# A change to a kernel

A Trainium2 kernel in Tile. Each change is traced through the code before it is run; then its result is given, and at the end why.

## The inputs

From the reference program:

~~~python
D_MODEL = 2048
BATCH = 1
SEQ = 256
DEPTH = 1
MLSTM_WIDTH = D_MODEL // 2
MLSTM_HEADS = 4
MLSTM_V_DIM = MLSTM_WIDTH // MLSTM_HEADS
MLSTM_QK_DIM = MLSTM_V_DIM // 2
MLSTM_CHUNK = 64
CONV_WIDTH = 4
S5_WIDTH = D_MODEL - MLSTM_WIDTH
S5_GROUP = 16
S5_GROUPS = S5_WIDTH // S5_GROUP
S5_STATE = 64
DT_MIN = 1e-3
DT_MAX = 1e-1
D_MIX = MLSTM_WIDTH + S5_WIDTH
QK_COLS = 2 * MLSTM_HEADS * MLSTM_QK_DIM
V_COLS = MLSTM_HEADS * MLSTM_V_DIM
O_COLS = MLSTM_WIDTH
GATE_COLS = MLSTM_HEADS
IN_COLS = QK_COLS + V_COLS + O_COLS + 2 * GATE_COLS + S5_WIDTH
D_FF = ((8 * D_MODEL // 3 + 255) // 256) * 256
EPS = 1e-6
kernel_name = "macaron_mlstm_s5_hybrid"
~~~

The reference program's inputs, by name, type and shape:

~~~text
x: float32 [1, 256, 2048]
ffn1_norm: float32 [1, 2048]
ffn1_w1: float32 [1, 2048, 5632]
ffn1_w3: float32 [1, 2048, 5632]
ffn1_w2: float32 [1, 5632, 2048]
mix_norm: float32 [1, 2048]
w_in: float32 [1, 2048, 4104]
conv_w: float32 [1, 4, 1024]
conv_b: float32 [1, 1024]
b_i: float32 [1, 4]
b_f: float32 [1, 4]
mlstm_norm: float32 [1, 1024]
lam_re: float32 [1, 64, 64]
lam_im: float32 [1, 64, 64]
log_dt: float32 [1, 64]
b_re: float32 [1, 64, 64, 16]
b_im: float32 [1, 64, 64, 16]
c_re: float32 [1, 64, 16, 64]
c_im: float32 [1, 64, 16, 64]
d_skip: float32 [1, 64, 16]
w_glu: float32 [1, 1024, 1024]
b_glu: float32 [1, 1024]
w_out: float32 [1, 2048, 2048]
ffn2_norm: float32 [1, 2048]
ffn2_w1: float32 [1, 2048, 5632]
ffn2_w3: float32 [1, 2048, 5632]
ffn2_w2: float32 [1, 5632, 2048]
final_norm: float32 [2048]
~~~

## The kernel

This version passes the check below. Parts that the changes do not touch are left out, as marked.

~~~python
from contextlib import ExitStack
import concourse.bass as bass
import concourse.tile as tile
from concourse import mybir
from concourse._compat import with_exitstack
from concourse.masks import make_identity
F32 = mybir.dt.float32
F32R = mybir.dt.float32r
AF = mybir.ActivationFunctionType
ALU = mybir.AluOpType
AX = mybir.AxisListType
PSUM = bass.MemoryType.PSUM
DRAM = bass.MemoryType.DRAM
P = 128
S = 256
TT = S // P
D = 2048
DFF = 5632
KD = D // P
NC = 512
KK = 2
FCH = DFF // NC
HALVES = (6, 5)
H = 4
DV = 256
L = 64
NCK = S // L
QK0, V0, O0, U0 = 0, 1024, 2048, 3080
GATE0 = 3072
GW = 36
NPAIR = 32
NJ = 8
HC = S // 2
EPS = 1e-6
S5_RATE = 0.69
AHEAD = 2
WIDE = 1088
WARM = 7
MAGIC = 12582912.0
LOG2E = 1.4426950408889634
LN2_HI, LN2_LO = 0.693359375, -2.12194440054690583e-4
INV2PI = 0.15915494309189535
TWO_PI = 6.283185307179586476925286766559
def _two_pi_parts():
    import math
    parts, rest = [], TWO_PI
    for bits in (8, 8, 8):
        e = math.floor(math.log2(abs(rest)))
        step = 2.0 ** (e - bits + 1)
        part = math.trunc(rest / step) * step
        parts.append(part)
        rest -= part
    parts.append(rest + 2.4492935982947064e-16)
    return parts
class _Layer:
    def __init__(self, ctx, tc, a, out):
        self.ctx, self.tc, self.nc, self.a, self.out = ctx, tc, tc.nc, a, out
        self.hooks = []
        self.bg = []
        self.rate = 1
        self.credit = 0
        self.steps = self.plan()
        self.ahead = []
    def pool(self, name, bufs=1, space=None, ctx=None):
        kw = {"space": space} if space is not None else {}
        if space is None:
            kw["reuse_waits"] = "tile"
        return (ctx or self.ctx).enter_context(self.tc.tile_pool(name=name, bufs=bufs, **kw))
    def after(self, steps, fn):
        self.hooks.append([steps, fn])
    def tick(self):
# ... lines 72 to 83 left out
    def drain_bg(self):
        while self.bg:
            self.bg.pop(0)()
    def bank(self):
        return self.tp.tile([P, 512], F32, name="tpb")
    def pair(self):
        return [self.acc.tile([P, 512], F32, name="accb") for _ in range(TT)]
    def plan(self):
        steps = []
        def add(name, ks, c0, n=NC):
            steps.extend((name, k, KK, c0, n) for k in ks[::KK])
        def ffn(l):
            c0 = 0
            for n in HALVES:
                for c in range(c0, c0 + n):
                    add(f"ffn{l}_w1", range(KD), c * NC)
                    add(f"ffn{l}_w3", range(KD), c * NC)
                for o in range(3 if l == 2 and c0 else 4):
                    add(f"ffn{l}_w2", range(4 * c0, 4 * (c0 + n)), o * NC)
                c0 += n
        ffn(1)
        for c in range(2):
# ... lines 106 to 121 left out
        return steps
    def weights(self, name, k, kk, c0, n):
        while self.steps and len(self.ahead) <= AHEAD:
            step = self.steps.pop(0)
            self.ahead.append((step, self.fetch(*step)))
        step, w = self.ahead.pop(0)
        assert step == (name, k, kk, c0, n), (step, name, k, kk, c0, n)
        return w
    def fetch(self, name, k, kk, c0, n):
        nc = self.nc
        view = self.wview(name)
        raw = self.wraw.tile([P, KK * NC], F32, name="wraw")[:, :kk * n]
        nc.sync.dma_start(out=raw.rearrange("p (k n) -> p k n", n=n), in_=view[:, k:k + kk, c0:c0 + n])
        hi = self.whi.tile([P, KK * NC], F32R, name="whi")[:, :kk * n]
        nc.scalar.copy(hi, raw)
        lo = self.wlo.tile([P, KK * NC], F32R, name="wlo")[:, :kk * n]
        nc.vector.tensor_sub(lo, raw, hi.bitcast(F32))
        return hi.rearrange("p (k n) -> p k n", n=n), lo.rearrange("p (k n) -> p k n", n=n)
    def step_tok(self, acc, xs, part, w, n, first, last):
        nc = self.nc
        wh, wl = w
        todo, late = [], []
        for kk, (k, _) in enumerate(part):
            xh, xl = xs(k)
            for t in range(TT):
# ... lines 147 to 151 left out
        for t, x, wt in todo:
            left.pop(0)
            nc.tensor.matmul(acc[t][:, :n], lhsT=x, rhs=wt, start=first and t not in seen,
                             stop=last and t not in left)
            seen.add(t)
    def gemm_tok(self, acc, xs, view, ks, c0, n, first=True, last=True):
        for i in range(0, len(ks), KK):
            part = ks[i:i + KK]
            w = self.weights(view, part[0][1], len(part), c0, n)
            self.step_tok(acc, xs, part, w, n, first and i == 0, last and i + KK >= len(ks))
            self.tick()
    def start(self, acc, view, gain):
        W = lambda i: self.weights(view, i * KK, KK, 0, NC)
        M = lambda i, w: self.step_tok(acc, self.xs, [(i * KK, 0), (i * KK + 1, 0)], w, NC, i == 0, i == 7)
        T = lambda c, halves=(0, 1): self.transpose_x(c, gain, halves)
        ET = mybir.EngineType
        with self.tc.manual_schedule(engines={ET.PE, ET.Activation, ET.DVE}):
            self.load_x(0, 0, NC // 2)
            T(0, (0,))
            self.ahead.append((self.steps[0], self.fetch(*self.steps.pop(0))))
            self.load_x(0, NC // 2, NC)
            T(0, (1,))
            self.ahead.append((self.steps[0], self.fetch(*self.steps.pop(0))))
            self.load_x(1)
            for i in range(8):
                M(i, W(i))
                if i % 2 == 0 and i < 6:
                    T(i // 2 + 1)
                if i % 2 == 0 and i < 4:
                    self.load_x(i // 2 + 2)
                if i >= 4:
                    self.sumsq(i - 4)
        self.finish_rstd()
    def gemm_ch(self, acc, xs, view, nk, c0):
        nc = self.nc
        for k0 in range(0, nk, KK):
            wh, wl = self.weights(view, k0, KK, c0, NC)
            kw = dict(skip_group_check=True)
            o = lambda nt: acc[nt // 2][:, (nt % 2) * S:(nt % 2 + 1) * S]
            ns = lambda nt: slice(nt * P, (nt + 1) * P)
            for kk in range(KK):
                xh, xl = xs(k0 + kk)
                for nt in range(4):
                    st = k0 + kk == 0 and nt % 2 == 0
                    nc.tensor.matmul(o(nt), lhsT=wh[:, kk, ns(nt)], rhs=xh, start=st, stop=False, **kw)
                    nc.tensor.matmul(o(nt), lhsT=wh[:, kk, ns(nt)], rhs=xl, start=False, stop=False, **kw)
            for kk in range(KK):
                xh, xl = xs(k0 + kk)
                sp = k0 + kk == nk - 1
                for nt in range(4):
                    nc.tensor.matmul(o(nt), lhsT=wl[:, kk, ns(nt)], rhs=xh, start=False, stop=sp, **kw)
            self.tick()
    def wview(self, name):
        return self.a[name][0].rearrange("(k p) n -> p k n", p=P)
    def setup(self):
# ... lines 207 to 211 left out
        self.whi = self.pool("whip", 3)
# ... lines 213 to 215 left out
        self.s5p = self.pool("s5p", 2)
        self.dram = self.ctx.enter_context(self.tc.tile_pool(name="s5dram", bufs=1, space=DRAM))
        self.acc = self.ctx.enter_context(self.tc.tile_pool(name="acc", bufs=4, space=PSUM))
        self.tp = self.ctx.enter_context(self.tc.tile_pool(name="tp", bufs=4, space=PSUM))
        c = self.const
        self.x = [self.xp.tile([P, TT, NC], F32, name=f"x{i}") for i in range(4)]
        xin = self.a["x"][0].rearrange("(t p) n -> p t n", p=P)
        vec0 = self.s5p.tile([KD, P], F32, name="vec0", tag="s5k0")
        nc.sync.dma_start(out=vec0, in_=self.a["ffn1_norm"][0].rearrange("(k p) -> k p", p=P))
        self.load_x = lambda i, a=0, b=NC: nc.sync.dma_start(out=self.x[i][:, :, a:b],
                                                             in_=xin[:, :, i * NC + a:i * NC + b])
        idle = self.junkp.tile([P, NC + 112], F32, name="junk")[:, :NC]
        nc.vector.memset(idle, 0.0)
        self.idle = idle.bitcast(mybir.dt.bfloat16)[:, :NC]
        self.warm(WARM)
        self.ident = c.tile([P, P], F32, name="ident")
        make_identity(nc, self.ident)
        self.ones = c.tile([P, P], F32, name="ones")
        nc.vector.memset(self.ones, 1.0)
        nc.scalar.activation(self.ones[:, 0:1], self.ones[:, 0:1], AF.Square)
        self.mhalf = c.tile([P, 72], F32, name="mhalf")[:, :8]
        nc.vector.memset(self.mhalf, -0.5)
        self.cols0 = c.tile([P, KD], F32, name="cols0")
        b = self.bank()
        nc.tensor.transpose(b[:, :KD], vec0, self.ident[:KD, :KD])
        nc.vector.tensor_copy(self.cols0, b[:, :KD])
        rows = 16 + 16 + 32 + 8 * 4
        vecs = self.s5p.tile([rows, P], F32, name="vecs", tag="s5k0")
# ... lines 244 to 257 left out
        self.cols = c.tile([P, rows], F32, name="cols")
        def late():
            b = self.bank()
            nc.tensor.transpose(b[:, :rows], vecs, self.ident[:rows, :rows])
            nc.vector.tensor_copy(self.cols, b[:, :rows])
            w = where["b_glu"]
            nc.vector.tensor_scalar(self.cols[:, w:w + 8], self.cols[:, w:w + 8], 0.5, None, op0=ALU.mult)
            w = where["mlstm_norm"]
            nc.vector.tensor_scalar(self.cols[:, w:w + 8], self.cols[:, w:w + 8], 0.5, None, op0=ALU.mult)
        self.after(6, late)
        self.col = lambda name, i: self.cols[:, where[name] + i:where[name] + i + 1]
        self.gcol = c.tile([GW, 1], F32, name="gcol")
        nc.vector.memset(self.gcol, 0.0)
        for i, name in enumerate(("b_i", "b_f")):
            nc.gpsimd.dma_start(out=self.gcol[32 * i:32 * i + H, :], in_=self.a[name][0].rearrange("(h o) -> h o", o=1))
        self.wgr = c.tile([P, KD, 2 * H], F32, name="wgr")
    def warm(self, n):
        b = self.bank()
        for i in range(n):
            self.tc.keep_in_program_order(self.nc.tensor.matmul(
                b, lhsT=self.idle[:, :P], rhs=self.idle, start=True, stop=True))
    def new_xT(self):
        self.xh = [None] * 4
        self.xl = [None] * 4
        self.ss = self.small.tile([P, TT, 5], F32, name="ss")
    def square(self, dst, src):
        junk = self.junkp.tile([P, NC], F32, name="junk")[:, :src.shape[-1]]
        return self.nc.scalar.activation(junk, src, AF.Square, accum_out=dst)
    def sumsq(self, c):
        for t in range(TT):
            self.square(self.ss[:, t, c:c + 1], self.x[c][:, t, :])
    def transpose_x(self, c, gain, halves=(0, 1)):
        nc = self.nc
        if halves[0] == 0:
            self.xh[c] = self.xTp.tile([P, 4, S], F32R, name=f"xh{c}")
            self.xl[c] = self.xTp.tile([P, 4, S], F32R, name=f"xl{c}")
        xh, xl = self.xh[c], self.xl[c]
        for half in halves:
            b = self.bank()
            for i in range(2):
                kt = half * 2 + i
                for t in range(TT):
                    o = i * S + t * P
                    nc.tensor.transpose(b[:, o:o + P], self.x[c][:, t, kt * P:(kt + 1) * P], self.ident)
            for i in range(2):
                kt = half * 2 + i
                g = gain(c * 4 + kt)
                src = b[:, i * S:(i + 1) * S]
                nc.scalar.activation(xh[:, kt, :], src, AF.Copy, scale=g)
            for i in range(2):
                kt = half * 2 + i
                g = gain(c * 4 + kt)
                src = b[:, i * S:(i + 1) * S]
                nc.vector.scalar_tensor_tensor(xl[:, kt, :], src, g, xh[:, kt, :].bitcast(F32),
                                               op0=ALU.mult, op1=ALU.subtract)
    def xs(self, k):
        return self.xh[k // 4][:, k % 4, :], self.xl[k // 4][:, k % 4, :]
    def finish_rstd(self):
        nc = self.nc
        tot = self.small.tile([P, TT], F32, name="tot")
        nc.vector.tensor_reduce(tot, self.ss[:, :, 0:4], op=ALU.add, axis=AX.X)
        ms = self.small.tile([P, TT], F32, name="ms")
        nc.vector.tensor_scalar(ms, tot, 1.0 / D, EPS, op0=ALU.mult, op1=ALU.add)
        rstd = self.small.tile([P, TT], F32, name="rstd")
        nc.gpsimd.tensor_tensor(rstd, ms, self.mhalf[:, :TT], op=ALU.pow)
        self.rstd = rstd
    def ffn(self, l, chunk_done):
        nc = self.nc
        w1, w3, w2 = (f"ffn{l}_{n}" for n in ("w1", "w3", "w2"))
        with ExitStack() as ctx:
            gp = self.pool(f"g{l}", HALVES[0], ctx=ctx)
            fp = self.pool(f"f{l}", 2, ctx=ctx)
            self.ffn_ctx(l, ctx)
            c0 = 0
            for hi_, n in enumerate(HALVES):
                gs = []
                self.rate = self.ffn1_rate if l == 1 else 1
                for c in range(n):
                    cc = c0 + c
                    ks = [(k, k) for k in range(KD)]
                    p1 = self.pair()
# ... lines 339 to 343 left out
                    for t in range(TT):
                        s.append(fp.tile([P, NC], F32, name=f"s{t}"))
# ... lines 346 to 351 left out
                    gh = gp.tile([P, 4, S], F32R, name="gh")
                    gl = gp.tile([P, 4, S], F32R, name="gl")
# ... lines 354 to 369 left out
    def tail(self, w2, gs, c0):
        nc = self.nc
        V = nc.vector
# ... lines 373 to 375 left out
        for half in range(2):
            col = c * NC + half * W
            ws = []
            for i, k0 in enumerate(range(0, n, 4)):
                raw = self.wraw.tile([P, KK * NC], F32, name="wraw")
                nc.sync.dma_start(out=raw.rearrange("p (k n) -> p k n", n=W),
                                  in_=self.wview(w2)[:, c0 * 4 + k0:c0 * 4 + k0 + 4, col:col + W])
                if half and i < 4:
                    hi = self.xTp.tile([P, 4, S], F32R, name=f"xh{i}").rearrange("p k n -> p (k n)")
                    lo = self.xTp.tile([P, 4, S], F32R, name=f"xl{i}").rearrange("p k n -> p (k n)")
                else:
                    hi = self.whi.tile([P, KK * NC], F32R, name="whi")
                    lo = self.wlo.tile([P, KK * NC], F32R, name="wlo")
# ... lines 389 to 402 left out
        for t in range(TT):
# ... lines 404 to 408 left out
            tot = self.small.tile([P, 1], F32, name=f"ftot{t}")
            V.tensor_reduce(tot, self.ss[:, t, :], op=ALU.add, axis=AX.X)
            V.tensor_scalar(tot, tot, 1.0 / D, EPS, op0=ALU.mult, op1=ALU.add)
            r = self.small.tile([P, 1], F32, name=f"frstd{t}")
# ... lines 413 to 423 left out
    def tail_mm(self, acc, ts, gs, i, n, w):
        nc = self.nc
        wh, wl = w
        gh, gl = gs[i]
        for kk in range(4):
            st, sp = i == 0 and kk == 0, i * 4 + kk == n - 1
            for t in ts:
                o = acc[t][:, :NC // 2]
                tt = slice(t * P, (t + 1) * P)
                nc.tensor.matmul(o, lhsT=gh[:, kk, tt], rhs=wh[:, kk, :], start=st, stop=False)
                nc.tensor.matmul(o, lhsT=gh[:, kk, tt], rhs=wl[:, kk, :], start=False, stop=False)
                nc.tensor.matmul(o, lhsT=gl[:, kk, tt], rhs=wh[:, kk, :], start=False, stop=sp)
# ... lines 436 to 448 left out
    def ffn_ctx(self, l, ctx):
        if l == 1:
            self.s5_params(ctx)
        else:
            nc = self.nc
            fn = self.pool("fnp", ctx=ctx).tile([P, D], F32, name="fn")
            nc.scalar.dma_start(out=fn, in_=self.a["final_norm"].partition_broadcast(P))
            self.fn = fn
    def s5_params(self, ctx):
# ... lines 458 to 460 left out
        V, G = nc.vector, nc.gpsimd
        n = [0]
        def T(w=NPAIR, dt=F32):
            n[0] += 1
            return sp.tile([P, w], dt, name=f"sp{n[0]}")
        lamrow = sp.tile([NPAIR, 2, P], F32, name="lamrow")
        ldrow = sp.tile([1, 64], F32, name="ldrow")
        braw = [sp.tile([P, NPAIR, 16], F32, name=f"braw{i}") for i in range(2)]
        craw = [sp.tile([P, NJ, 64], F32, name=f"craw{i}") for i in range(2)]
        tasks = self.bg
        def load(**kw):
            tasks.append(lambda: nc.gpsimd.dma_start(**kw))
# ... lines 473 to 485 left out
        maskh = sp.tile([P, 2], F32, name="maskh")
        maskg = sp.tile([P, 2], F32, name="maskg")
        maskq = sp.tile([P, 4], F32, name="maskq")
# ... lines 489 to 521 left out
        s1, s2, em1, sc, t0 = T(dt=I32), T(dt=I32), T(), T(), T()
        def f_dt():
            exp_parts(ld, em1, s1, s2)
            V.scalar_tensor_tensor(dt_, em1, 1.0, s1.bitcast(F32), op0=ALU.add, op1=ALU.mult)
            V.tensor_tensor(dt_, dt_, s2.bitcast(F32), op=ALU.mult)
        tasks.append(f_dt)
        s1b, s2b, em1b = T(dt=I32), T(dt=I32), T()
        def f_ea():
            V.tensor_tensor(ar, lr, dt_, op=ALU.mult)
            exp_parts(ar, em1b, s1b, s2b)
            V.tensor_tensor(sc, s1b.bitcast(F32), s2b.bitcast(F32), op=ALU.mult)
            V.scalar_tensor_tensor(ea, em1b, 1.0, s1b.bitcast(F32), op0=ALU.add, op1=ALU.mult)
            V.tensor_tensor(ea, ea, s2b.bitcast(F32), op=ALU.mult)
            V.tensor_tensor(eam1, em1b, sc, op=ALU.mult)
            V.scalar_tensor_tensor(eam1, sc, -1.0, eam1, op0=ALU.add, op1=ALU.add)
        tasks.append(f_ea)
        NA = 8 * NPAIR
        ang, nn, h2, sh, ch = T(NA), T(NA), T(NA), T(NA), T(NA)
        cosA, sinA, omc = T(NA), T(NA), T()
        av = ang.rearrange("p (m i) -> p m i", m=8)
        def f_ang():
            V.tensor_tensor(av[:, 0, :], li, dt_, op=ALU.mult)
            for m in range(1, 8):
                V.tensor_scalar(av[:, m, :], av[:, 0, :], float(2 ** m), None, op0=ALU.mult)
            V.tensor_scalar(nn, ang, INV2PI, MAGIC, op0=ALU.mult, op1=ALU.add)
            V.tensor_scalar(nn, nn, MAGIC, None, op0=ALU.subtract)
            for part in _two_pi_parts():
                V.scalar_tensor_tensor(ang, nn, -part, ang, op0=ALU.mult, op1=ALU.add)
            V.tensor_scalar(ang, ang, 0.5, None, op0=ALU.mult)
            V.tensor_tensor(h2, ang, ang, op=ALU.mult)
        tasks.append(f_ang)
        def f_sin():
            cs, f = [], 1.0
            for i in range(1, 7):
                f *= -(2 * i) * (2 * i + 1)
                cs.append(1.0 / f)
            cs = cs[::-1]
            V.tensor_scalar(sh, h2, cs[0], None, op0=ALU.mult)
            for cf in cs[1:]:
                V.scalar_tensor_tensor(sh, sh, cf, h2, op0=ALU.add, op1=ALU.mult)
            V.scalar_tensor_tensor(sh, sh, 1.0, ang, op0=ALU.add, op1=ALU.mult)
        tasks.append(f_sin)
        def f_cos():
# ... lines 565 to 570 left out
            for cf in cs[1:]:
                V.scalar_tensor_tensor(ch, ch, cf, h2, op0=ALU.add, op1=ALU.mult)
            V.tensor_scalar(ch, ch, 1.0, None, op0=ALU.add)
            V.scalar_tensor_tensor(sinA, sh, 2.0, ch, op0=ALU.mult, op1=ALU.mult)
            V.scalar_tensor_tensor(nn, sh, 2.0, sh, op0=ALU.mult, op1=ALU.mult)
# ... lines 576 to 581 left out
        self.R = self.const.tile([P, NPAIR], F32, name="R")
        def f_fac():
# ... lines 584 to 590 left out
            V.tensor_tensor(t1, t1, t2, op=ALU.add)
            V.reciprocal(t0, t1)
            V.tensor_tensor(t1, nr, lr, op=ALU.mult)
            V.tensor_tensor(t2, lbi, li, op=ALU.mult)
            V.tensor_tensor(t1, t1, t2, op=ALU.add)
            V.tensor_tensor(fr, t1, t0, op=ALU.mult)
            V.tensor_tensor(t1, lbi, lr, op=ALU.mult)
            V.tensor_tensor(t2, nr, li, op=ALU.mult)
            V.tensor_tensor(t1, t1, t2, op=ALU.subtract)
            V.tensor_tensor(fi, t1, t0, op=ALU.mult)
        tasks.append(f_fac)
        bb = [[sp.tile([P, NPAIR, 16], F32, name=f"bb{ta}{ri}") for ri in range(2)] for ta in range(2)]
        tb = sp.tile([P, NPAIR, 16], F32, name="tb")
        def cmul(dst, x, yr, yi):
            yr_, yi_ = (y.unsqueeze(2).broadcast_to([P, NPAIR, 16]) for y in (yr, yi))
            V.tensor_tensor(dst[0], x[0], yr_, op=ALU.mult)
            V.tensor_tensor(tb, x[1], yi_, op=ALU.mult)
            V.tensor_tensor(dst[0], dst[0], tb, op=ALU.subtract)
            V.tensor_tensor(dst[1], x[0], yi_, op=ALU.mult)
            V.tensor_tensor(tb, x[1], yr_, op=ALU.mult)
            V.tensor_tensor(dst[1], dst[1], tb, op=ALU.add)
        tasks.append(lambda: cmul(bb[1], braw, fr, fi))
        tasks.append(lambda: cmul(bb[0], bb[1], lbr, lbi))
        self.spill = [[self.dram.tile([P, w], F32, name=f"spill{nm}{j}") for nm, w in
                       (("rot", 1024), ("w1", 512), ("w2", 512), ("k0", 128))] for j in range(NJ)]
        def per_j(j):
# ... lines 617 to 619 left out
            tr = [st.tile([P, 4, 64], F32, name=f"tr{i}") for i in range(2)]
            def table(lo, hi):
                if lo == 0:
                    G.memset(rv[:, 0, :, 0:1], 1.0)
                    G.memset(rv[:, 1, :, 0:1], 0.0)
                for l in range(lo, hi):
                    k = 1 << l
                    pc, ps = (v[:, l + 1, ii].unsqueeze(2).broadcast_to([P, 4, k]) for v in (cv, sv))
                    for a, (u0, u1, op) in enumerate(((pc, ps, ALU.subtract), (ps, pc, ALU.add))):
                        G.tensor_tensor(tr[0][:, :, :k], rv[:, 0, :, 0:k], u0, op=ALU.mult)
                        G.tensor_tensor(tr[1][:, :, :k], rv[:, 1, :, 0:k], u1, op=ALU.mult)
                        G.tensor_tensor(rv[:, a, :, k:2 * k], tr[0][:, :, :k], tr[1][:, :, :k], op=op)
            stg = [st.tile([P, 4, 2, 2, 16], F32, name=f"stg{ri}") for ri in range(2)]
            def stage_b():
                mh = maskh.unsqueeze(1).unsqueeze(3).broadcast_to([P, 4, 2, 16])
                for ri in range(2):
                    for ta in range(2):
                        src = bb[ta][ri][:, ii, :].unsqueeze(2).broadcast_to([P, 4, 2, 16])
                        V.tensor_tensor(stg[ri][:, :, ta], src, mh, op=ALU.mult)
            stc = [st.tile([P, 2, 64], F32, name=f"stc{ri}") for ri in range(2)]
            def stage_c():
                for ri in range(2):
                    src = craw[ri][:, j, :].unsqueeze(1).broadcast_to([P, 2, 64])
                    self.tc.keep_in_program_order(V.tensor_tensor(
                        stc[ri], src, maskg.unsqueeze(2).broadcast_to([P, 2, 64]), op=ALU.mult))
            def trans():
                b = self.bank()
                for ri in range(2):
                    sv_ = stg[ri].rearrange("p (m d) t g h -> p m (d t g h)", d=2)
                    for m in range(2):
                        o = (ri * 2 + m) * P
                        nc.tensor.transpose(b[:, o:o + P], sv_[:, m, :], self.ident)
                nc.scalar.copy(w1, b)
                b2 = self.bank()
                for ri in range(2):
                    nc.tensor.transpose(b2[:, ri * P:(ri + 1) * P], stc[ri].rearrange("p g q -> p (g q)"), self.ident)
                nc.scalar.copy(w2[:, 0:128], b2[:, 0:128])
                nc.scalar.activation(w2[:, 128:256], b2[:, 128:256], AF.Copy, scale=-1.0)
            tw = [st.tile([P, 4, 32], F32, name=f"tw{i}") for i in range(2)]
            def clam():
                w = w2.rearrange("p (a q r) -> p a q r", a=4, q=4)
                lr_, li_ = (v[:, ii].unsqueeze(2).broadcast_to([P, 4, 32]) for v in (lbr, lbi))
                V.tensor_tensor(tw[0], w[:, 0], lr_, op=ALU.mult)
                V.tensor_tensor(tw[1], w[:, 1], li_, op=ALU.mult)
                V.tensor_tensor(w[:, 2], tw[0], tw[1], op=ALU.add)
                V.tensor_tensor(tw[0], w[:, 1], lr_, op=ALU.mult)
                V.tensor_tensor(tw[1], w[:, 0], li_, op=ALU.mult)
                V.tensor_tensor(w[:, 3], tw[0], tw[1], op=ALU.subtract)
            def kzero():
                b = self.bank()
                for q in range(4):
                    qs = slice(q * 32, (q + 1) * 32)
                    for ri in range(2):
                        nc.tensor.matmul(b[qs, 0:32], lhsT=stg[ri][:, q, 1].rearrange("p g h -> p (g h)"),
                                         rhs=w2[:, ri * P + q * 32:ri * P + (q + 1) * 32],
                                         start=(ri == 0), stop=(ri == 1), tile_position=(0, q * 32))
                V.tensor_tensor(k0.rearrange("p (q r) -> p q r", q=4),
                                b[:, 0:32].unsqueeze(1).broadcast_to([P, 4, 32]),
                                maskq.unsqueeze(2).broadcast_to([P, 4, 32]), op=ALU.mult)
            def spill():
                for t, d in zip((rot, w1, w2, k0), self.spill[j]):
                    nc.gpsimd.dma_start(out=d, in_=t)
# ... lines 682 to 687 left out
    def s5_tiles(self, skip=None):
        return [self.s5p.tile([P, w], F32, name=f"s5{nm}") if i != skip else None for i, (nm, w) in
                enumerate((("rot", 1024), ("w1", 512), ("w2", 512), ("k0", 128)))]
    def mixer(self, chunk_done):
        nc = self.nc
        V, G, A = nc.vector, nc.gpsimd, nc.scalar
        self.drain_bg()
        self.rate = 1
        with ExitStack() as ctx:
            ma = self.pool("mixa", ctx=ctx)
            mp = self.pool("mix", ctx=ctx)
            tp2 = self.pool("mix2", 2, ctx=ctx)
            win, wglu, wout = "w_in", "w_glu", "w_out"
            ks = [(k, k) for k in range(KD)]
            rstd = lambda t: self.rstd[:, t:t + 1]
            rB = mp.tile([P, S], F32, name="rB")
            hrstd = mp.tile([P, TT], F32, name="hrstd")
            def make_rB():
                b = self.bank()
                for t in range(TT):
                    dg = tp2.tile([P, S], F32, name="dg", tag="th")[:, :P]
                    V.tensor_scalar(dg, self.ident, rstd(t), None, op0=ALU.mult)
                    nc.tensor.matmul(b[:, t * P:(t + 1) * P], lhsT=self.ones, rhs=dg, start=True, stop=True)
                V.tensor_copy(rB, b[:, :S])
                V.tensor_scalar(hrstd, self.rstd, 0.5, None, op0=ALU.mult)
            self.after(7, make_rB)
            uT = [ma.tile([P, 4, 2, HC], F32, name=f"uT{i}", tag=f"uT{i}") for i in range(2)]
            u4 = [ma.tile([P, 8, HC], F32, name=f"u4{i}", tag=f"u4{i}") for i in range(2)]
            def evac_u(hf, acc):
                for b in range(2):
                    V.tensor_tensor(uT[hf][:, 2 * b:2 * b + 2].rearrange("p j t c -> p j c t"),
                                    acc[b].rearrange("p (j c t) -> p j c t", j=2, t=2),
                                    rB.rearrange("p (c t) -> p c t", t=2).unsqueeze(1).broadcast_to([P, 2, HC, 2]),
                                    op=ALU.mult)
                v4 = u4[hf].rearrange("p (j e) c -> p j e c", e=2)
                for q in range(4):
                    for ta in range(2):
                        r = (q % 2) * 64 + ta * 32
                        nc.gpsimd.dma_start(out=v4[r:r + 32, :, q // 2, :],
                                            in_=uT[hf][q * 32:(q + 1) * 32, :, ta, :])
            yT = ma.tile([P, NJ, S], F32, name="yT")
            yh = ma.tile([P, NJ, S], F32R, name="yh")
            yl = ma.tile([P, NJ, S], F32R, name="yl")
            Ss = [mp.tile([P, 4, HC + 1], F32, name=f"S{i}") for i in range(2)]
            for i in range(2):
                G.memset(Ss[i][:, :, 0:1], 0.0)
            Rt = [mp.tile([P, 4, HC], F32, name=f"Rt{i}") for i in range(2)]
            for i in range(2):
                G.memset(Rt[i][:, :, 0:1], 0.0)
            w1x = [mp.tile([P, 4, 2, P], F32, name=f"w1x{i}") for i in range(2)]
            for i in range(2):
                G.memset(w1x[i], 0.0)
            def s5(j):
                hf, jj = j // 4, j % 4
                env = {}
                def load():
                    rot, _, w2, k0 = self.s5_tiles(1)
                    for t, d in zip((rot, w2, k0), (self.spill[j][0],) + tuple(self.spill[j][2:])):
                        nc.sync.dma_start(out=t, in_=d)
                    w1 = w1x[j % 2]
                    for d in range(2):
                        nc.sync.dma_start(out=w1[d * 64:(d + 1) * 64, :, d, :], in_=self.spill[j][1]
                                          [d * 64:(d + 1) * 64, :].rearrange("p (r c) -> p r c", c=P))
                    rv = rot.rearrange("p (a q c) -> p a q c", a=2, q=4)
                    At = [mp.tile([P, 4, HC], F32, name=f"A{i}") for i in range(4)]
                    A.copy(Rt[j % 2][:, :, 1:],
                           self.R[:, 4 * j:4 * j + 4].unsqueeze(2).broadcast_to([P, 4, HC - 1]))
                    env["t"] = rv, w1, w2, k0, At
                def drive():
                    rv, w1, w2, k0, At = env["t"]
                    X = []
                    for ri in range(2):
                        b = self.bank()
                        for q in range(4):
                            nc.tensor.matmul(b[:, q * P:(q + 1) * P], lhsT=w1[:, ri * 2 + q // 2, q % 2, :],
                                             rhs=u4[hf][:, 2 * jj + q // 2, :], start=True, stop=True)
                        X.append(b.rearrange("p (q c) -> p q c", q=4))
                    cs, sn = rv[:, 0], rv[:, 1]
                    V.tensor_tensor(At[0], X[0], cs, op=ALU.mult)
                    V.tensor_tensor(At[3], X[0], sn, op=ALU.mult)
                    V.tensor_tensor(At[1], X[1], sn, op=ALU.mult)
                    V.tensor_tensor(At[2], X[1], cs, op=ALU.mult)
                    G.tensor_tensor(At[0], At[0], At[1], op=ALU.add)
                    G.tensor_tensor(At[2], At[2], At[3], op=ALU.subtract)
                def scan():
                    rv, w1, w2, k0, At = env["t"]
                    for a in (0, 2):
                        x = At[a].rearrange("p q c -> p (q c)")
                        V.tensor_tensor_scan(x, Rt[j % 2].rearrange("p q c -> p (q c)"), x, 0.0,
                                             op0=ALU.mult, op1=ALU.add)
                def unrotate():
                    rv, w1, w2, k0, At = env["t"]
                    cs, sn = rv[:, 0], rv[:, 1]
                    zr, zi, Bt = At[0], At[2], (At[1], At[3])
                    G.tensor_tensor(Bt[0], zr, cs, op=ALU.mult)
                    G.tensor_tensor(Bt[1], zi, sn, op=ALU.mult)
                    G.tensor_tensor(Ss[0][:, :, 1:], Bt[0], Bt[1], op=ALU.subtract)
                    G.tensor_tensor(Bt[0], zi, cs, op=ALU.mult)
                    G.tensor_tensor(Bt[1], zr, sn, op=ALU.mult)
                    G.tensor_tensor(Ss[1][:, :, 1:], Bt[0], Bt[1], op=ALU.add)
                def emit():
                    rv, w1, w2, k0, At = env["t"]
                    b = self.bank()
                    kw = dict(skip_group_check=True)
                    nc.tensor.matmul(b[:, 0:HC], lhsT=k0, rhs=uT[hf][:, jj, 0, :], start=True, stop=False, **kw)
                    for ta in range(2):
                        for ri in range(2):
                            for q in range(4):
                                qs = slice(q * 32, (q + 1) * 32)
                                o = ((1 - ta) * 2 + ri) * P + q * 32
                                nc.tensor.matmul(b[qs, ta * HC:(ta + 1) * HC], lhsT=w2[:, o:o + 32],
                                                 rhs=Ss[ri][:, q, ta:ta + HC], start=False, stop=(ri == 1),
                                                 tile_position=(0, q * 32), **kw)
                    V.scalar_tensor_tensor(yT[:, j, :], uT[hf][:, jj].rearrange("p t c -> p (t c)"),
                                           self.col("d_skip", j), b[:, :S], op0=ALU.mult, op1=ALU.add)
                def act():
                    A.activation(yT[:, j, :], yT[:, j, :], AF.Gelu_apprx_tanh)
                    A.copy(yh[:, j, :], yT[:, j, :])
                    V.tensor_sub(yl[:, j, :], yT[:, j, :], yh[:, j, :].bitcast(F32))
                return [load, drive, scan, unrotate, emit, act]
# ... lines 808 to 812 left out
            def u_chunk(hf):
                acc = self.pair()
                self.gemm_ch(acc, self.xs, win, KD, U0 + hf * NC)
                evac_u(hf, acc)
            self.rate = 0
            u_chunk(0)
            wg = mp.tile([P, 2, KD, GW], F32R, name="wg", tag="qkc")
            G.memset(wg.bitcast(F32), 0.0)
            for g in range(2):
                A.copy(wg[:, 0, :, 32 * g:32 * g + H], self.wgr[:, :, g * H:(g + 1) * H])
            for g in range(2):
                V.tensor_sub(wg[:, 1, :, 32 * g:32 * g + H], self.wgr[:, :, g * H:(g + 1) * H],
                             wg[:, 0, :, 32 * g:32 * g + H].bitcast(F32))
            gbank = self.bank()
            for k in range(KD):
                xh, xl = self.xs(k)
                for i, (w, x) in enumerate(((0, xh), (0, xl), (1, xh))):
                    nc.tensor.matmul(gbank[0:GW, 0:S], lhsT=wg[:, w, k, :], rhs=x, start=(k == 0 and i == 0),
                                     stop=(k == KD - 1 and i == 2))
            Dm = mp.tile([P, H, 384], F32, name="Dm")
            em = mp.tile([P, TT, H], F32, name="em")
            for i, part in zip((1, 8, 12), self.gates(ma, mp, gbank, rB, Dm, em)):
                self.after(i, part)
            self.rate = S5_RATE
            u_chunk(1)
            oth = mp.tile([P, TT, 1024], F32, name="oth")
            for c in range(2):
                acc = self.pair()
                self.gemm_tok(acc, self.xs, win, ks, O0 + c * NC, NC)
                for t in range(TT):
                    dst = oth[:, t, c * NC:(c + 1) * NC]
                    A.activation(dst, acc[t], AF.Tanh, scale=hrstd[:, t:t + 1])
                    G.tensor_scalar(dst, dst, 1.0, None, op0=ALU.add)
            qkc = mp.tile([P, 8, S], F32, name="qkc", tag="qkc")
            qkp = [None] * 2
            def conv(hf, i):
                j = hf * 4 + i
                src = qkp[hf][:, i, :]
                o = qkc[:, j, :]
                V.tensor_scalar(o, src[:, 3:3 + S], self.col("conv_w", 24 + j), self.col("conv_b", j),
                                op0=ALU.mult, op1=ALU.add)
                for w in range(3):
                    V.scalar_tensor_tensor(o, src[:, w:w + S], self.col("conv_w", w * 8 + j), o,
                                           op0=ALU.mult, op1=ALU.add)
                A.activation(o, o, AF.Silu)
            def scores(h):
                b = self.bank()
                q, k = qkc[:, h, :], qkc[:, 4 + h, :]
                nc.tensor.matmul(b[:, 0:S], lhsT=k[:, 0:P], rhs=q, start=True, stop=True)
                nc.tensor.matmul(b[:, S:S + P], lhsT=k[:, P:S], rhs=q[:, P:S], start=True, stop=True)
                V.scalar_tensor_tensor(Dm[:, h, :], b[:, :384], float(P) ** -0.5, Dm[:, h, :],
                                       op0=ALU.mult, op1=ALU.mult)
            for hf in range(2):
                acc = self.pair()
                self.gemm_ch(acc, self.xs, win, KD, QK0 + hf * NC)
                qkp[hf] = ma.tile([P, WIDE], F32, name=f"qkp{hf}", tag=f"qkp{hf}")[:, :4 * (S + 3)].rearrange("p (j s) -> p j s", j=4)
                G.memset(qkp[hf][:, :, 0:3], 0.0)
                for b in range(2):
                    V.tensor_tensor(qkp[hf][:, 2 * b:2 * b + 2, 3:], acc[b].rearrange("p (j s) -> p j s", j=2),
                                    rB.unsqueeze(1).broadcast_to([P, 2, S]), op=ALU.mult)
                for i in range(4):
                    self.after(1 + 2 * i, lambda hf=hf, i=i: conv(hf, i))
            vx = []
            hm, hmh, hml = [None], [None] * 2, [None] * 2
            def heads(c):
                banks = [[self.bank() for t in range(TT)] for h in range(2)]
                ss = tp2.tile([P, TT, 2], F32, name="hss")
                den = tp2.tile([P, TT, 2], F32, name="den")
                for h in range(2):
                    hh = 2 * c + h
                    for t in range(TT):
                        o = banks[h][t][:, :DV + 1]
                        nc.tensor.matmul(o, lhsT=Dm[:, hh, t * P:(t + 1) * P], rhs=vx[c][:, 0, h, :],
                                         start=True, stop=(t == 0))
                        if t == 1:
                            nc.tensor.matmul(o, lhsT=Dm[:, hh, S:S + P], rhs=vx[c][:, 1, h, :],
                                             start=False, stop=True)
                        junk = self.junkp.tile([P, NC], F32, name="junk")
                        A.activation(junk[:, :DV], o[:, :DV], AF.Square, accum_out=ss[:, t, h:h + 1])
                        V.tensor_copy(den[:, t, h:h + 1], o[:, DV:])
                V.scalar_tensor_tensor(den, den, -1.0, den, op0=ALU.mult, op1=ALU.max)
                V.tensor_tensor(den, den, em[:, :, 2 * c:2 * c + 2], op=ALU.max)
                V.reciprocal(den, den)
                V.tensor_tensor(ss, ss, den, op=ALU.mult)
                V.tensor_tensor(ss, ss, den, op=ALU.mult)
                V.tensor_scalar(ss, ss, 1.0 / DV, EPS, op0=ALU.mult, op1=ALU.add)
                G.tensor_tensor(ss, ss, self.mhalf[:, 0:4].rearrange("p (t h) -> p t h", t=2), op=ALU.pow)
                V.tensor_tensor(den, den, ss, op=ALU.mult)
                if c == 0:
                    hm[0] = mp.tile([P, TT, H, DV], F32, name="hm", tag="qkc")
                for h in range(2):
                    hh = 2 * c + h
                    for t in range(TT):
                        V.scalar_tensor_tensor(hm[0][:, t, hh, :], banks[h][t][:, :DV], den[:, t, h:h + 1],
                                               oth[:, t, hh * DV:(hh + 1) * DV], op0=ALU.mult, op1=ALU.mult)
            def heads_T(c):
                hmh[c] = ma.tile([P, 4, S], F32R, name=f"hmh{c}", tag=f"qkp{c}")
                hml[c] = ma.tile([P, 4, S], F32R, name=f"hml{c}", tag=f"vx{c}")
                for half in range(2):
                    b = self.bank()
                    hh = 2 * c + half
                    for i in range(2):
                        for t in range(TT):
                            o = i * S + t * P
                            nc.tensor.transpose(b[:, o:o + P], hm[0][:, t, hh, i * P:(i + 1) * P], self.ident)
                    for i in range(2):
                        kt = half * 2 + i
                        g = self.col("mlstm_norm", c * 4 + kt)
                        src = b[:, i * S:(i + 1) * S]
                        A.activation(hmh[c][:, kt, :], src, AF.Copy, scale=g)
                        V.scalar_tensor_tensor(hml[c][:, kt, :], src, g, hmh[c][:, kt, :].bitcast(F32),
                                               op0=ALU.mult, op1=ALU.subtract)
            for c in range(2):
                v = ma.tile([P, WIDE], F32, name=f"vx{c}", tag=f"vx{c}")[:, :4 * (DV + 1)].rearrange("p (t h d) -> p t h d", t=TT, h=2)
                G.memset(v[:, :, :, DV:], 1.0)
                vx.append(v)
                acc = self.pair()
                self.gemm_tok(acc, self.xs, win, ks, V0 + c * NC, NC)
                for t in range(TT):
                    A.activation(v[:, t, :, 0:DV], acc[t].rearrange("p (h d) -> p h d", h=2), AF.Copy, scale=rstd(t))
                if c == 0:
                    for h in range(H):
                        scores(h)
                    self.after(1, lambda: heads(0))
                    self.after(4, lambda: heads_T(0))
                else:
                    self.after(1, lambda: heads(1))
                    self.after(4, lambda: heads_T(1))
            hx = lambda k: (hmh[k // 4][:, k % 4, :], hml[k // 4][:, k % 4, :])
            def add_x(c, acc):
                for t in range(TT):
                    xt = self.x[c][:, t, :]
                    V.tensor_tensor(xt, acc[t], xt, op=ALU.add)
            a0, a1 = self.pair(), self.pair()
            lo, hi = [(k, k) for k in range(4)], [(k, k) for k in range(4, 8)]
            self.gemm_tok(a0, hx, wout, lo, 0, NC, last=False)
            self.gemm_tok(a1, hx, wout, lo, NC, NC, last=False)
            self.gemm_tok(a0, hx, wout, hi, 0, NC, first=False)
            add_x(0, a0)
            self.gemm_tok(a1, hx, wout, hi, NC, NC, first=False)
# ... lines 953 to 958 left out
            hsh = [ma.tile([P, 4, S], F32R, name=f"hsh{i}", tag=f"uT{i}") for i in range(2)]
            hsl = [ma.tile([P, 4, S], F32R, name=f"hsl{i}", tag=f"u4{i}") for i in range(2)]
            def evac_glu(hf, acc):
                for i in range(4):
                    j = hf * 4 + i
                    th = tp2.tile([P, S], F32, name="th")
                    A.activation(th, acc[i // 2][:, (i % 2) * S:(i % 2 + 1) * S], AF.Tanh, scale=0.5,
                                 bias=self.col("b_glu", j))
                    hs = tp2.tile([P, S], F32, name="hs")
# ... lines 968 to 983 left out
    def gates(self, ma, mp, gbank, rB, Dm, em):
        nc = self.nc
        V, G, A = nc.vector, nc.gpsimd, nc.scalar
        raw = ma.tile([GW, 4, S], F32, name="g_rows", tag="vx1")
        rows = raw[0:H]
        more = ma.tile([H, 4, S], F32, name="g_more", tag="qkp1")
        E = ma.tile([H, NCK, S], F32, name="g_E", tag="vx0")
        li, f, bc, M = (rows[:, i, :] for i in range(4))
        e, rmask = more[:, 0, :], more[:, 1, :]
        oneh = more[:, 2:4, :].rearrange("p a (b c) -> p (a b) c", c=P)
        E0 = li
        mr = e
        zero = mp.tile([H, L], F32, name="g_zero")
        mp_ = mp.tile([H, NCK + 1], F32, name="g_mp")
        ec = mp.tile([P, 8, H], F32, name="g_ec")
        def rows_part():
            V.tensor_tensor(raw[:, 0, :], gbank[0:GW, 0:S], rB[0:GW, :], op=ALU.mult)
            V.tensor_scalar(raw[:, 0, :], raw[:, 0, :], self.gcol, None, op0=ALU.add)
            V.tensor_copy(f, raw[32:32 + H, 0, :])
            V.memset(rmask, 1.0)
# ... lines 1004 to 1007 left out
            A.activation(e, e, AF.Ln, bias=self.ones[0:H, 0:1])
            V.scalar_tensor_tensor(f, f, 0.0, e, op0=ALU.min, op1=ALU.subtract)
            V.tensor_tensor_scan(bc, rmask, f, 0.0, op0=ALU.mult, op1=ALU.add)
            V.tensor_tensor(E0, li, bc, op=ALU.subtract)
            V.memset(mp_, 0.0)
            for c in range(NCK):
                s = slice(c * L, (c + 1) * L)
                e1 = slice(c * L + L - 1, c * L + L)
                V.tensor_tensor_scan(M[:, s], zero, E0[:, s], mp_[:, c:c + 1], op0=ALU.add, op1=ALU.max)
                V.tensor_tensor(mp_[:, c + 1:c + 2], M[:, e1], bc[:, e1], op=ALU.add)
            for c in range(NCK):
                if c:
                    V.tensor_scalar(E[:, c, 0:c * L], E[:, c - 1, 0:c * L], bc[:, c * L - 1:c * L], None, op0=ALU.add)
                    V.tensor_copy(E[:, c, c * L:], E0[:, c * L:])
                else:
                    V.tensor_copy(E[:, c, :], E0)
            V.tensor_tensor(mr, bc, M, op=ALU.add)
            V.tensor_scalar(oneh, self.ident[0:H, 0:H].unsqueeze(2).broadcast_to([H, H, P]), -1.0, None, op0=ALU.mult)
        def columns_part():
            b = self.bank()
            src = [E[:, c, 0:P] for c in range(NCK)] + [E[:, c, P:S] for c in (2, 3)] + [mr[:, 0:P], mr[:, P:S]]
            for i, s in enumerate(src):
                nc.tensor.transpose(b[:, i * H:(i + 1) * H], s, self.ident[0:H, 0:H])
            V.tensor_copy(ec, b[:, 0:8 * H].rearrange("p (i h) -> p i h", h=H))
            A.activation(em, ec[:, 6:8, :], AF.Exp, scale=-1.0)
        def matrix_part():
            for h2 in range(2):
                b = self.bank()
                for hh in range(2):
                    h = h2 * 2 + hh
                    mb = b[:, hh * S:(hh + 1) * S]
                    nc.tensor.matmul(mb, lhsT=oneh[:, h, :], rhs=M, start=True, stop=True)
                    for c in range(NCK):
                        V.tensor_scalar(Dm[:, h, c * L:(c + 1) * L], mb[:, c * L:(c + 1) * L], ec[:, c, h:h + 1], 0.0,
                                        op0=ALU.add, op1=ALU.min)
                    for c in (2, 3):
                        V.tensor_scalar(Dm[:, h, S + (c - 2) * L:S + (c - 1) * L], mb[:, c * L:(c + 1) * L],
                                        ec[:, 2 + c, h:h + 1], 0.0, op0=ALU.add, op1=ALU.min)
                    A.activation(Dm[:, h, :], Dm[:, h, :], AF.Exp)
            for o in (0, S):
                v = Dm[:, :, o:o + P]
                G.affine_select(out=v, in_=v, pattern=[[0, H], [1, P]], compare_op=ALU.is_ge, fill=0.0,
                                base=0, channel_multiplier=-1)
        return [rows_part, columns_part, matrix_part]
    def run(self):
        nc = self.nc
        self.setup()
        self.new_xT()
        def then(gain):
            def done(c):
                if c == 0:
                    self.new_xT()
                self.sumsq(c)
                if c == 3:
                    self.finish_rstd()
                    self.after(2, lambda: self.transpose_x(c, gain))
                else:
                    self.after(1, lambda: self.transpose_x(c, gain))
            return done
        self.ffn(1, then(lambda k: self.col("mix_norm", k)))
        self.mixer(then(lambda k: self.col("ffn2_norm", k)))
        xf = []
        def done(c):
            if c == 0:
                self.new_xT()
            self.sumsq(c)
            for t in range(TT):
                nc.gpsimd.tensor_tensor(self.x[c][:, t, :], self.x[c][:, t, :], self.fn[:, c * NC:(c + 1) * NC],
                                        op=ALU.mult)
        self.ffn(2, done)
@with_exitstack
def layer_kernel(ctx: ExitStack, tc: tile.TileContext, a: dict, out: bass.AP):
    ET = mybir.EngineType
    with tc.manual_schedule(engines={ET.SP}):
        _Layer(ctx, tc, a, out).run()
_INS = ["x", "ffn1_norm", "ffn1_w1", "ffn1_w3", "ffn1_w2", "mix_norm", "w_in", "conv_w", "conv_b", "b_i", "b_f",
        "mlstm_norm", "lam_re", "lam_im", "log_dt", "b_re", "b_im", "c_re", "c_im", "d_skip", "w_glu", "b_glu",
        "w_out", "ffn2_norm", "ffn2_w1", "ffn2_w3", "ffn2_w2", "final_norm"]
_OUT = (1, S, D)
def kernel(**inputs):
# ... lines 1088 to 1094 left out
    for name in _INS:
        v = _np.ascontiguousarray(inputs[name])
        arrays[f"in_{name}_dram"] = v
        args[name] = nc.dram_tensor(f"in_{name}_dram", v.shape, _mybir.dt.from_np(v.dtype), kind="ExternalInput").ap()
    out = nc.dram_tensor("out_0_dram", _OUT, F32, kind="ExternalOutput").ap()
# ... lines 1100 to 1104 left out
~~~

## The check

Each version is built for the chip and then run in the instruction-level simulator with its race detector on. The run must end, and the outputs must be finite and agree with the reference within bounds. A version can fail by a data race, a semaphore race, a deadlock, NaN or inf, wrong values, a read of memory that it has not written, or a refusal by the build. The simulator fills memory that was never written with NaN and refuses most reads of bytes that still belong to an earlier tile. Tile gives a tile its slot at its first write; tiles of one tag take their slots in the order in which the code first writes them, while other ready work may be reordered; a deadlock over slots is found when the kernel is built.

## Change 1, to the kernel above

~~~diff
--- before.py
+++ after.py
@@ -35,7 +35,8 @@
 S5_RATE = 0.69
 AHEAD = 2
 WIDE = 1088
-WARM = 7
+WARM = 8
+MORE_WARM = 4
 MAGIC = 12582912.0
 LOG2E = 1.4426950408889634
 LN2_HI, LN2_LO = 0.693359375, -2.12194440054690583e-4
@@ -166,11 +167,11 @@
         T = lambda c, halves=(0, 1): self.transpose_x(c, gain, halves)
         ET = mybir.EngineType
         with self.tc.manual_schedule(engines={ET.PE, ET.Activation, ET.DVE}):
-            self.load_x(0, 0, NC // 2)
+            self.load_x(0)
             T(0, (0,))
             self.ahead.append((self.steps[0], self.fetch(*self.steps.pop(0))))
-            self.load_x(0, NC // 2, NC)
             T(0, (1,))
+            self.warm(MORE_WARM)
             self.ahead.append((self.steps[0], self.fetch(*self.steps.pop(0))))
             self.load_x(1)
             for i in range(8):
@@ -750,8 +751,8 @@
                                           [d * 64:(d + 1) * 64, :].rearrange("p (r c) -> p r c", c=P))
                     rv = rot.rearrange("p (a q c) -> p a q c", a=2, q=4)
                     At = [mp.tile([P, 4, HC], F32, name=f"A{i}") for i in range(4)]
-                    A.copy(Rt[j % 2][:, :, 1:],
-                           self.R[:, 4 * j:4 * j + 4].unsqueeze(2).broadcast_to([P, 4, HC - 1]))
+                    self.tc.keep_in_program_order(A.copy(
+                        Rt[j % 2][:, :, 1:], self.R[:, 4 * j:4 * j + 4].unsqueeze(2).broadcast_to([P, 4, HC - 1])))
                     env["t"] = rv, w1, w2, k0, At
                 def drive():
                     rv, w1, w2, k0, At = env["t"]
@@ -931,10 +932,10 @@
                 for t in range(TT):
                     A.activation(v[:, t, :, 0:DV], acc[t].rearrange("p (h d) -> p h d", h=2), AF.Copy, scale=rstd(t))
                 if c == 0:
-                    for h in range(H):
-                        scores(h)
-                    self.after(1, lambda: heads(0))
-                    self.after(4, lambda: heads_T(0))
+                    for h, n in enumerate((1, 2, 5, 6)):
+                        self.after(n, lambda h=h: scores(h))
+                    self.after(4, lambda: heads(0))
+                    self.after(7, lambda: heads_T(0))
                 else:
                     self.after(1, lambda: heads(1))
                     self.after(4, lambda: heads_T(1))
@@ -1034,15 +1035,17 @@
             for h2 in range(2):
                 b = self.bank()
                 for hh in range(2):
+                    nc.tensor.matmul(b[:, hh * S:(hh + 1) * S], lhsT=oneh[:, h2 * 2 + hh, :], rhs=M,
+                                     start=True, stop=True)
+                for hh in range(2):
                     h = h2 * 2 + hh
                     mb = b[:, hh * S:(hh + 1) * S]
-                    nc.tensor.matmul(mb, lhsT=oneh[:, h, :], rhs=M, start=True, stop=True)
-                    for c in range(NCK):
-                        V.tensor_scalar(Dm[:, h, c * L:(c + 1) * L], mb[:, c * L:(c + 1) * L], ec[:, c, h:h + 1], 0.0,
-                                        op0=ALU.add, op1=ALU.min)
-                    for c in (2, 3):
-                        V.tensor_scalar(Dm[:, h, S + (c - 2) * L:S + (c - 1) * L], mb[:, c * L:(c + 1) * L],
-                                        ec[:, 2 + c, h:h + 1], 0.0, op0=ALU.add, op1=ALU.min)
+                    for o, c0, n in ((0, 0, NCK), (S, NCK, NCK // 2)):
+                        t0 = S - n * L
+                        V.tensor_tensor(Dm[:, h, o:o + n * L].rearrange("p (c t) -> p c t", c=n),
+                                        mb[:, t0:].rearrange("p (c t) -> p c t", c=n),
+                                        ec[:, c0:c0 + n, h:h + 1].broadcast_to([P, n, L]), op=ALU.add)
+                    V.tensor_scalar(Dm[:, h, :], Dm[:, h, :], 0.0, None, op0=ALU.min)
                     A.activation(Dm[:, h, :], Dm[:, h, :], AF.Exp)
             for o in (0, S):
                 v = Dm[:, :, o:o + P]
~~~

### Trace

1. Hunks in order.
 - Constants: `WARM` 7 to 8, new `MORE_WARM = 4`.
 - `start`: x[0] is loaded by one DMA instead of two, and `self.warm(MORE_WARM)` is added. It touches a `tpb` bank and `self.idle`.
 - `load` in `s5`: the `A.copy` into `Rt[j % 2]` is wrapped in `keep_in_program_order`.
 - V loop, c == 0: `scores(h)` moves to hooks 1, 2, 5, 6; `heads(0)` moves from 1 to 4, `heads_T(0)` from 4 to 7. It touches `qkc`, `Dm`, `vx`, `hm` (tag `qkc`) and `tpb` banks.
 - `matrix_part`: both matmuls of a bank come first, then two broadcast adds and one min over `Dm[:, h, :]`.

2. Warm-up. Are the bytes behind `self.idle` still its own at the second call? It is a `junk` tile, and the next `junk` writer is `square`, reached through `self.sumsq(i - 4)` at i = 4. `warm(MORE_WARM)` stands before the i loop, and `transpose_x` allocates no junk. The bf16 view `[:, :NC]` covers 1024 bytes of the 2048 set by `nc.vector.memset(idle, 0.0)`. The junk slot is therefore released after these four matmuls, and they wait on nothing later.

3. Banks at the start: warm takes 1, cols0 takes 2, T halves take 3 and 4, and the new warm takes the fifth. Does the fifth find a slot? The first warm bank has only its 8 matmuls as accessors, all earlier on PE, so it frees. T(1) then needs the cols0 bank, already copied by DVE before. The PE, Activation and DVE program orders all point backwards. This holds.

4. The x load: `load_x(0)` uses a=0, b=NC, so all 512 columns of both t are written before T(0,(0,)) reads columns 0 to 255 and T(0,(1,)) reads 256 to 511. The two `self.ahead.append` calls still pop steps 0 and 1. Only timing changes.

5. The Rt copy: its destination was last read by `scan` of j-2 and its source `self.R` was written in the background tasks that `drain_bg` empties. The driver lines of the s5 stages are left out. As printed, the copy allocates no slot, and an order in program sequence adds only backward edges.

6. `matrix_part` values. First pass: o=0, c0=0, n=4, t0=0. Dm columns 0 to 255 get `mb` plus ec[:, 0:4, h], as before. Second: o=256, c0=4, n=2, t0=128. Dm columns 256 to 383 get mb[128:256] plus ec[:, 4:6, h]; the old code used `2 + c` for c = 2, 3, so 4 and 5. The broadcast [P, n, 1] to [P, n, 64] matches in shape. Min with 0 over 384 columns follows, all of them written. The tensor_tensor has one PSUM input, `mb`, and one in SBUF, which fits the Trainium skill's PSUM page (at most one tensor input from PSUM).

7. Does the second `start=True` matmul in one bank damage the first result? The PSUM page says that `first_mm` clears the written bits over the bank but leaves the data. Nothing accumulates here, and the columns 0 to 255 and 256 to 511 are disjoint. Values stand.

8. The deferred scores, data first. The hooks are placed after the c = 0 V gemm, and the c = 1 gemm has 16/2 = 8 ticks. Part of `tick` is left out; the first argument of `after` is a count of steps. Then the order is: tick 1 scores(0), tick 2 scores(1), tick 4 heads(0), tick 5 scores(2), tick 6 scores(3), tick 7 heads_T(0). heads(0) reads Dm 0 and 1, both scaled by then. heads(1) is hooked after the gemm and reads Dm 2 and 3, scaled at ticks 5 and 6. The conv hooks 1, 3, 5, 7 of hf = 1 all ran in the c = 0 gemm. Data order is right.

9. Next the storage. Who owns the `qkc` slot at tick 4? `qkc = mp.tile([P, 8, S], F32, name="qkc", tag="qkc")`, and `mp = self.pool("mix", ctx=ctx)` has bufs=1. heads(0) makes `hm[0] = mp.tile([P, TT, H, DV], F32, name="hm", tag="qkc")` and writes it in its last loop. Before the change, all four scores had been emitted before that write. Now scores(2) and scores(3) read `qkc[:, h, :]` and `qkc[:, 4 + h, :]` after it in program order. A slot is released only after all accessors of its tile, so the first write of `hm` must wait for the matmuls of scores(2) and scores(3).

10. Could the scheduler simply hoist scores(2) and (3) ahead of the `hm` write? Outside `start`, only SP is under manual schedule, so PE and DVE work may be reordered. The hoisted matmuls need a bank, however: `b = self.bank()`, tag `tpb`, bufs=4. heads(0) takes `banks = [[self.bank() for t in range(TT)] for h in range(2)]`, four banks, each first written by its Dm matmul. Tiles of one tag are first written in code order, so the bank of scores(2) comes fifth, after these four.

11. When do those four free? Each is read by the Square, by `V.tensor_copy(den...)`, and finally by `V.scalar_tensor_tensor(hm[0][:, t, hh, :], banks[h][t][:, :DV], ...)`. Bank [0][0] is thus held until the first `hm` write. All four slots are occupied from their matmuls until then. With bufs=4 there is no spare, and the `acc` pool is separate.

12. The cycle: first `hm` write needs the `qkc` slot; that needs the scores(2) matmul; that needs a `tpb` slot; that needs a read of a heads(0) bank by an instruction which writes `hm`. No choice of ready work breaks it, since each edge is a slot or a data edge. Could a bank of earlier work help? No: all four slots must be taken by heads(0)'s banks, which precede the fifth in tag order.

13. Weighing. The warm-up, the x load, the kept copy and `matrix_part` all close. The deferred scores leave a slot cycle between tag `qkc` (one slot) and tag `tpb` (four slots), present on every schedule, and slot deadlocks are found at build, before any value or stale read could show. The forecast is that the build will report a deadlock around the `hm` write.

Verdict before the run: it deadlocks (chance of passing: 4 in 100).

### Result

The version deadlocked.

~~~text
DeadlockException: Deadlock detected!
Tile hm_8538 (needed by I-8539, InstTensorScalarPtr from kernel.py::907) is waiting for a slot of tag 'qkc' of pool 'mix' (bufs=1); all of that tag's slots are held by qkc_7549.
Tile tpb_8561 (needed by I-8562, InstMatmult from kernel.py::862) is waiting for a slot of tag 'tpb' (without tag= or offset=, a tile's tag is its name) of pool 'tp' (bufs=4); all of that tag's slots are held by tpb_8506, tpb_8507, tpb_8508, tpb_8509.
Tile whi_8748 (needed by I-8749, InstTensorCopy from kernel.py::137) is waiting for a slot of tag 'whi' (without tag= or offset=, a tile's tag is its name) of pool 'whip' (bufs=3); all of that tag's slots are held by whi_8607, whi_8645, whi_8688.
Tile s5w2_8824 (needed by I-8827, InstDMACopy from kernel.py::747) is waiting for a slot of tag 's5w2' (without tag= or offset=, a tile's tag is its name) of pool 's5p' (bufs=2); all of that tag's slots are held by s5w2_8249, s5w2_8476.
If the tiles on a line above must be live at the same time, raise bufs= for their tag or give some of them another tag.
  line 1103, in kernel: with _tile.TileContext(nc) as tc:
~~~

## Trying a fix

Steps 9 to 12 hold: hm_8538 wants the single `qkc` slot, held by qkc_7549 for the deferred scores, whose bank tpb_8561 waits on heads(0)'s tpb_8506 to tpb_8509. All scores must precede `heads(0)`; counts 5 and 6 break that. The whi_8748 and s5w2_8824 lines are likely followers.

~~~diff
--- before.py
+++ after.py
@@ -933,5 +933,5 @@
                     A.activation(v[:, t, :, 0:DV], acc[t].rearrange("p (h d) -> p h d", h=2), AF.Copy, scale=rstd(t))
                 if c == 0:
-                    for h, n in enumerate((1, 2, 5, 6)):
+                    for h, n in enumerate((1, 2, 3, 3)):
                         self.after(n, lambda h=h: scores(h))
                     self.after(4, lambda: heads(0))
~~~

All four scores now come at ticks 1 to 3, before `heads(0)` at 4. Their banks precede its four, and each is freed by its own `Dm` product, so `qkc` can be released before `hm` is written. Two hooks share tick 3, but they touch different heads, so their order is free. `heads_T(0)` stays at 7, within the gemm's eight ticks. What remains is a fault in `matrix_part` or the kept copy that the deadlock hid, which seems unlikely. Chance of passing: 90 in 100.

The patched version passed the check.

The run confirms that the slot cycle is gone and that the rest of the change passes together; no hunk was tested alone, and the patched version was not run on a chip. The patch cures the fault. "All scores must precede `heads(0)`" is too strong: a separate slot for `hm` would also break the cycle. Tick positions rest on left-out lines of `tick`. The spreading of `scores` past `heads(0)` is given up.

## Why change 1 failed

The deciding rule comes from the statement of the check: a tile gets its slot at its first write, and tiles of one tag are first written in code order. A deferred reader of the old tile that needs a bank of its own cannot be moved ahead of banks first written before it. Before the change the loop emitted all four `scores` before `heads(0)`, so their banks came first and drained through their own `Dm` products.

On a chip. The build stops while the instructions are being ordered, so no program exists and nothing reaches a chip.

The trace in hindsight. The forecast was right, and steps 9 to 12 decided it; they hold. Recounted: 2 × 2 banks in `heads`, bufs=4, and 16/2 = 8 ticks in the `c = 1` gemm.

Steps 5 and 8 rested on left-out lines, the s5 stage driver and `tick`. The failing version never ran the values of steps 4, 6 and 7; the patched version keeps those lines and passed. The patched version departs from the order of step 8: it runs the last two scores before `heads(0)`.

To carry over. When work that reads a tile is deferred past code that first writes another tile of the same tag, and that write needs the slot of the tile being read, check whether the deferred reader itself needs a slot, such as a PSUM bank, that only the blocked writer or work that waits for it can free.
